# A change to a kernel

A Trainium2 kernel in Tile for eight cores. Each change is traced through the code before it is run; then its result is given, and at the end why.

## The inputs

From the reference program:

~~~python
D_MODEL = 1024
BATCH = 1
SEQ = 256
DEPTH = 2
GRID_W = 64
NA_HEADS = 4
NA_HEAD_DIM = 64
NA_KH = 8
NA_KW = 16
NA_QB = 16
MLA_HEADS = 4
MLA_Q_LORA = 256
MLA_KV_LORA = 128
MLA_NOPE = 64
MLA_ROPE = 32
MLA_V = 64
GQA_HEADS = 8
GQA_KV_HEADS = 2
GQA_HEAD_DIM = 64
N_BRANCHES = 3
FFN_HIDDEN = -(-8 * D_MODEL // (3 * 256)) * 256
Q_BLOCK = 128
ROPE_THETA = 10000.0
AXIAL_THETA = 10000.0
NORM_EPS = 1e-6
N_MOD = 6
kernel_name = "hybrid_na_mla_gqa_encoder"
_drawn_inputs = setup_float32
def setup_float32(seed: int = 0) -> dict:
    key = jax.random.key(0)
    ks = jax.random.split(key, 24)
    f32 = jnp.float32
    def w(k, shape, fan_in):
        return jax.random.normal(k, shape, f32) * fan_in ** -0.5
    def gain(k, shape):
        return 1.0 + 0.02 * jax.random.normal(k, shape, f32)
    L, D = DEPTH, D_MODEL
    return {
        "x": jax.random.normal(ks[0], (BATCH, SEQ, D), f32),
        "c": jax.random.normal(ks[1], (BATCH, D), f32),
        "ada_w": w(ks[2], (L, D, N_MOD * D), D),
        "ada_b": 0.02 * jax.random.normal(ks[3], (L, N_MOD * D), f32),
        "norm_mix_g": gain(ks[4], (L, D)),
        "norm_ffn_g": gain(ks[5], (L, D)),
        "w_in": w(ks[6], (L, D, _in_cols()), D),
        "na_rpb": 0.1 * jax.random.normal(ks[7], (L, NA_HEADS, 2 * NA_KH - 1, 2 * NA_KW - 1), f32),
        "mla_q_norm_g": gain(ks[8], (L, MLA_Q_LORA)),
        "mla_kv_norm_g": gain(ks[9], (L, MLA_KV_LORA)),
        "mla_w_uq": w(ks[10], (L, MLA_Q_LORA, MLA_HEADS * (MLA_NOPE + MLA_ROPE)), MLA_Q_LORA),
        "mla_w_ukv": w(ks[11], (L, MLA_KV_LORA, MLA_HEADS * (MLA_NOPE + MLA_V)), MLA_KV_LORA),
        "gqa_q_norm_g": gain(ks[12], (L, GQA_HEAD_DIM)),
        "gqa_k_norm_g": gain(ks[13], (L, GQA_HEAD_DIM)),
        "w_br_na": w(ks[14], (L, NA_HEADS * NA_HEAD_DIM, D), NA_HEADS * NA_HEAD_DIM),
        "w_br_mla": w(ks[15], (L, MLA_HEADS * MLA_V, D), MLA_HEADS * MLA_V),
        "w_br_gqa": w(ks[16], (L, GQA_HEADS * GQA_HEAD_DIM, D), GQA_HEADS * GQA_HEAD_DIM),
        "w_out": w(ks[17], (L, D, D), D),
        "ffn_w_gate_up": w(ks[18], (L, D, 2 * FFN_HIDDEN), D),
        "ffn_w_down": w(ks[19], (L, FFN_HIDDEN, D), FFN_HIDDEN),
        "final_norm_g": gain(ks[20], (D,)),
    }
def setup_float32(seed=0):
    import zlib
    import numpy as np
    out = dict(_drawn_inputs(seed))
    spreads = {}
    factors = {'norm_mix_g': 6.47,
     'norm_ffn_g': 3.02,
     'na_rpb': 4.574,
     'mla_q_norm_g': 8.0,
     'mla_kv_norm_g': 8.0,
     'gqa_q_norm_g': 8.0,
     'gqa_k_norm_g': 8.0,
     'final_norm_g': 2.969}
    for name, (base, spread) in spreads.items():
        noise = np.random.default_rng([zlib.crc32(name.encode()), seed]).standard_normal(out[name].shape)
        drawn = base * np.exp(spread * noise) if base else spread * noise
        out[name] = __import__('jax').numpy.asarray(drawn.astype(out[name].dtype))
    for name, factor in factors.items():
        out[name] = (out[name] * factor).astype(out[name].dtype)
    return out
def setup_inputs():
    return {k: jnp.asarray(v).astype(jnp.bfloat16) for k, v in setup_float32(0).items()}
~~~

## The kernel

This version passes the check below. Parts that the changes do not touch are left out, as marked.

~~~python
import numpy as np
import ml_dtypes
from concourse import mybir
import concourse.bass as bass
BF = mybir.dt.bfloat16
F16 = mybir.dt.float16
F32 = mybir.dt.float32
ACT = mybir.ActivationFunctionType
ALU = mybir.AluOpType
AX = mybir.AxisListType
ALL8 = ("core_a", "core_b", "hbm")
L, S, D = 2, 256, 1024
FH = 352
EPS = 1e-6
C_F, C_KR, C_KG, C_KN, C_QG, C_QN, C_VG, C_VN = 0, 48, 80, 144, 208, 336, 400, 464
WCOLS = 528
XS = 1.0 / 16
def input_shard_spec():
    return {
        "c": (None, ALL8),
        "ada_w": (None, ALL8, None),
        "w_br_na": (None, None, ALL8),
        "w_br_mla": (None, None, ALL8),
        "w_br_gqa": (None, None, ALL8),
        "w_out": (None, None, ALL8),
        "ffn_w_down": (None, None, ALL8),
    }
def _tables():
# ... lines 29 to 33 left out
    def group(pos):
        ang = (pos[:, None].astype(np.float32) * inv[None, :].astype(np.float32)).astype(np.float64)
        c, s = np.cos(ang), np.sin(ang)
        return np.concatenate([c, c], 1), np.concatenate([-s, s], 1)
# ... lines 38 to 60 left out
    m = np.tile(vflip, (2, 4)).astype(np.float32)
# ... lines 62 to 70 left out
def kernel(tc, ins, outs):
    nc = tc.nc
    ins = {k: v if isinstance(v, bass.AP) else v[:] for k, v in ins.items()}
# ... lines 74 to 80 left out
    with contextlib.ExitStack() as es:
        cp = es.enter_context(tc.sbuf_pool(name="cp", bufs=1))
        wk = es.enter_context(tc.sbuf_pool(name="wk", bufs=1))
        pp = es.enter_context(tc.psum_pool(name="pp", bufs=1))
        ET = mybir.EngineType
        es.enter_context(tc.manual_schedule(engines={ET.Activation, ET.PE, ET.DVE, ET.Pool, ET.SP}))
        def bank(i, shape, dt=F32, name="bk"):
            return pp.tile(shape, dt, name=name, tag=f"b{i}")
        def dma(out, in_, eng=None):
            in_ = in_ if isinstance(in_, bass.AP) else in_[:]
            (eng or sp).dma_start(out=out, in_=in_)
        def tables(name):
            act.preload_act_table_set(name)
        SILU, LNEXP = "silu_and_others", "natural_log_exp_and_others"
        xn = cp.tile([128, 2, D], BF, name="xn")
        tables(LNEXP)
        HC = (118, 117, 117)
        ccol = cp.tile([128, 1], BF, name="ccol")
        dma(ccol[:], ins["c"].rearrange("o d -> d o"))
        ij = cp.tile([128, 2, 128], BF, name="ij")
        adap = []
        def load_ada(l, q, eng=None):
            adap.append(cp.tile([128, 2048], BF, name=f"ada{l}{q}", tag="adap", bufs=5))
            n = 1024 if l + q == 0 else 512
            for o in range(0, 2048, n):
                dma(adap[-1][:, o:o + n], ins["ada_w"][l][:, 2048 * q + o:2048 * q + o + n], eng)
# ... lines 107 to 115 left out
        vec = cp.tile([128, 2, 128], BF, name="vec")
# ... lines 117 to 139 left out
        def pair(nm, shape, dt=F16):
            return [cp.tile(shape, dt, name=f"{nm}{l}") for l in range(L)]
        XW = 264
        mod0a = cp.tile([128, 9, 16], F32, name="mod0a")
        mod0b = cp.tile([128, 8, 32], F32, name="mod0b")
        mod1a = cp.tile([128, 8, 16], F32, name="mod1a")
        mod1b = cp.tile([128, 8, 32], F32, name="mod1b")
        both = lambda nm, shape: [cp.tile(shape, F16, name=nm)] * L
        fk = cp.tile([128, 256], F32, name="fk")
        fq = cp.tile([128, 2, 256], F32, name="fq")
# ... lines 150 to 153 left out
        h1 = [cp.tile([128, 8, (XW, 256)[u]], F16, name=f"h1{u}") for u in range(2)]
        sall = [cp.tile([8, 256], F32, name=f"sall{i}") for i in range(3)]
        stok = cp.tile([128, 8, 2], F32, name="stok")
        fin = cp.tile([128, 8, 2, 128], F16, name="fin")
        xo = cp.tile([128, 2, 128], BF, name="xo")
        shared = [mod0a, mod0b, mod1a, mod1b, fk, fq, oall[0], mall[0], xall[0]] + [a[0] for a in aall] + h1 + sall + [stok, fin]
        NS = 27
        cc = es.enter_context(tc.collective(
            replica_groups=[list(range(8))], shared_outs=[t[:] for t in shared], sems=NS))
        sem_i = iter(range(NS))
        gr = cp.tile([1, 2, L, 64], BF, name="gr")
        dma(gr[:, 0], ins["gqa_q_norm_g"].unsqueeze(0), pool_e)
        dma(gr[:, 1], ins["gqa_k_norm_g"].unsqueeze(0), pool_e)
        ones = cp.tile([128, 512], BF, name="ones")
        dve.memset(ones[:], 1.0)
        nones = cp.tile([1, 128], BF, name="nones")
        dve.memset(nones[:], -1.0)
        ones32 = cp.tile([128, 128], F32, name="ones32")
        dve.memset(ones32[:], 1.0)
        epst = cp.tile([128, 2], F32, name="epst")
        dve.memset(epst[:, 0:1], EPS)
        dve.memset(epst[:, 1:2], EPS * XS * XS)
        def warm(n, b=7):
            ps = bank(b, [128, 512])
            for _ in range(n):
                pe.matmul(ps[:], lhsT=ones[:, 0:128], rhs=ones[:], start=True, stop=True)
# ... lines 180 to 185 left out
        def load_attn(l, qs, part=("f", "k", "q"), eng=None, hk=hk):
            W = ins["w_in"][l].rearrange("(k p) f -> p k f", p=128)
            if wq[l] is None:
                wq[l] = cp.tile([128, 8, WCOLS], BF, name=f"wq{l}")
            w = wq[l]
            t2 = ins["w_in"][l][:, 1696:1952].rearrange("(k p) (t f) -> p k t f", p=128, t=2)
            for q in qs:
                ks = slice(4 * q, 4 * q + 4)
                if "k" in part:
                    if l:
                        dma(w[:, ks, C_KR:C_KR + 32], W[:, ks, 1152:1184], eng)
                    dma(w[:, ks, C_KG:C_KG + 64], t2[:, ks, 0, bass.ds(hk * 64, 64)], eng)
                if "f" in part:
                    dma(w[:, ks, C_F:C_F + 32], W[:, ks, bass.ds(spid * 32 + 768, 32)])
                    dma(w[:, ks, C_F + 32:C_F + 48], W[:, ks, bass.ds(spid * 16 + 1024, 16)])
                    dma(w[:, ks, C_KN:C_KN + 64], W[:, ks, bass.ds(h * 64 + 256, 64)])
                if "q" in part:
                    dma(w[:, ks, C_QN:C_QN + 64], W[:, ks, bass.ds(h * 64, 64)])
                    for s in range(1 + l):
                        k2 = slice(4 * q + 2 * s, 4 * q + 2 * s + 4 // (1 + l))
                        dma(w[:, k2, C_QG:C_QG + 128], W[:, k2, bass.ds(h * 128 + 1184, 128)])
        def load_v(l):
            W = ins["w_in"][l].rearrange("(k p) f -> p k f", p=128)
            t2 = ins["w_in"][l][:, 1696:1952].rearrange("(k p) (t f) -> p k t f", p=128, t=2)
            w = wq[l]
            for q in range(1 + l):
                ks = slice(4 * q, 4 * q + 4) if l else slice(0, 8)
                dma(w[:, ks, C_VG:C_VG + 64], t2[:, ks, 1, bass.ds(hk * 64, 64)])
                dma(w[:, ks, C_VN:C_VN + 64], W[:, ks, bass.ds(h * 64 + 512, 64)])
        def load_small(l, eng=None, h=h, hh=hh):
            rb[l] = cp.tile([128, 4, 64], BF, name=f"rb{l}")
            rp = ins["na_rpb"]
            for i in range(2):
                src = bass.AP(rp.tensor, l * 1860 + (5 - i) * 31 - 48,
                              [[465, 4], [62, 2], [1, 64], [31, 4], [1, 64]])
                dma(rb[l][64 * i:64 * i + 64],
                    src[bass.ds(h, 1), bass.ds(hh, 1)].rearrange("a b p r c -> (a b p) r c"), eng)
        def load_lat(l, h=h, eng=None):
            wukv[l] = cp.tile([128, 128], BF, name=f"wukv{l}")
            dma(wukv[l][:], ins["mla_w_ukv"][l][:, bass.ds(h * 128, 128)], eng)
            wuq[l] = cp.tile([128, 2, 96], BF, name=f"wuq{l}")
            wu = ins["mla_w_uq"][l].rearrange("(r a p) f -> a r p f", a=2, p=16)
            for a in range(2):
                dma(wuq[l][:, a], wu[a][:, :, bass.ds(h * 96, 96)], eng)
        def load_gate(l, bs=range(3)):
            if wgt[l] is None:
                wgt[l] = cp.tile([128, 8, 3, 128], BF, name=f"wgt{l}", tag="wgt")
            W = ins["w_in"][l].rearrange("(k p) f -> p k f", p=128)
            for b in bs:
                for q in range(2):
                    ks = slice(4 * q, 4 * q + 4)
                    dma(wgt[l][:, ks, b], W[:, ks, bass.ds(spid * 128 + (1952 + 1024 * b), 128)])
        def load_out(l):
            wbn[l] = cp.tile([128, 4, 128], BF, name=f"wbn{l}")
            dma(wbn[l][0:64], ins["w_br_na"][l].rearrange("(h p) f -> p h f", p=64))
            dma(wbn[l][64:128], ins["w_br_mla"][l].rearrange("(h p) f -> p h f", p=64))
            wbg[l] = cp.tile([128, 4, 128], BF, name=f"wbg{l}")
            wg_ = ins["w_br_gqa"][l].rearrange("(h p) f -> p h f", p=128)
            for q in range(2):
                dma(wbg[l][:, 2 * q:2 * q + 2], wg_[:, 2 * q:2 * q + 2])
            wo[l] = cp.tile([128, 8, 128], BF, name=f"wo{l}")
            w_ = ins["w_out"][l].rearrange("(k p) f -> p k f", p=128)
            for q in range(4):
                dma(wo[l][:, 2 * q:2 * q + 2], w_[:, 2 * q:2 * q + 2])
        def load_gu(l, qs):
            if wgu[l] is None:
                wgu[l] = cp.tile([128, 8, 2, FH], BF, name=f"wgu{l}", tag="wgu")
            W = ins["ffn_w_gate_up"][l].rearrange("(k p) f -> p k f", p=128)
            for gq in qs:
                g, q = gq // 4, gq % 4
                ks = slice(2 * q, 2 * q + 2)
                dma(wgu[l][:, ks, g], W[:, ks, bass.ds(spid * FH + 2816 * g, FH)])
        def load_down(l, qs=(0, 1, 2, 3, None), eng=None):
            if wdn[l] is None:
                wdn[l] = cp.tile([128, 8, 3, 128], BF, name=f"wdn{l}", tag="big3")
            wd = ins["ffn_w_down"][l].rearrange("(r q) f -> r q f", r=8)
            for q in qs:
                if q is None:
                    dma(wdn[l][117:118, :, 0], wd[:, 351:352].rearrange("r n f -> n r f"), eng)
                    continue
                rs_ = slice(2 * q, 2 * q + 2)
                dma(wdn[l][0:117, rs_].rearrange("p r c f -> p r (c f)"),
                    wd[rs_, 0:351].rearrange("r (n c) f -> n r (c f)", c=3), eng)
        nat = cp.tile([128, 2, 160], F32, name="nat")
# ... lines 270 to 272 left out
        mask = cp.tile([128, 2, 64], BF, name="mask")
# ... lines 274 to 277 left out
        trt = cp.tile([128, 128], F32, name="trt")
        dma(trt[64:128, :], tr_d[bass.ds(half, 1)].rearrange("o p c -> (o p) c"))
        dve.memset(trt[0:64, :], 1.0)
        holds = cp.tile([1, 16], F16, name="holds")
        holds32 = cp.tile([1, 16], F32, name="holds32")
        hold_i = iter(range(16))
        def hold(t):
            i = next(hold_i)
            dma(holds[:, i:i + 1] if t.dtype == F16 else holds32[:, i:i + 1], t)
        load_gate(0, range(1))
        def gather(dst, src, pat="R p f -> S p R f"):
            s = cc.sems[next(sem_i)]
            inc = cc.remote_dma_broadcast_einops(dst, src, remote_sem=s, repeat=pat)
            cc.wait_inc(s, inc, acquire=[dst])
        def gather_f(src):
            s = cc.sems[next(sem_i)]
            pat = "R p f -> S (R p) f"
            inc = cc.remote_dma_broadcast_einops(fk[:], src[32:48], remote_sem=s, repeat=pat)
            cc.wait_inc(s, inc, acquire=[fk[:]])
            s = cc.sems[next(sem_i)]
            inc = 0
            for a in range(2):
                inc += cc.remote_dma_broadcast_einops(fq[:, a], src[16 * a:16 * a + 16], remote_sem=s, repeat=pat)
            cc.wait_inc(s, inc, acquire=[fq[:]])
        def bc(ap_, shape):
            return ap_.broadcast_to(shape)
        def stt(out, in0, scalar, in1, op0, op1, eng=None, **kw):
            (eng or dve).scalar_tensor_tensor(out, in0, scalar, in1, op0, op1, **kw)
        flat = lambda a: a.rearrange("p a b -> p (a b)")
        sc = cp.tile([128, 4], F32, name="sc")
# ... lines 308 to 315 left out
        cs = cp.tile([128, 2], BF, name="cs")
# ... lines 317 to 319 left out
        id32 = cp.tile([128, 128], F32, name="id32")
        dve.tensor_copy(id32[:], ident)
        def mod_mm(ws, b, js=None, ps=None):
            n = 16 * len(ws)
            if ps is None:
                ps = bank(b, [128, n, 2])
            for j in js or range(n):
                pe.matmul(ps[:, j], lhsT=ws[j // 16][:, 128 * (j % 16):128 * (j % 16) + 128], rhs=cs[:],
                          start=True, stop=True)
            return ps
        def mod_send(ps, n, dst):
            m = wk.tile([128, n], F32, name=f"mp{n}")
            dve.tensor_reduce(out=m[:], in_=ps[:], axis=AX.X, op=ALU.add)
            gather(dst if isinstance(dst, bass.AP) else dst[:], m[:])
        mods = pair("mods", [128, 48], F32)
        def mod_sum(src, l, o, n):
            r_ = wk.tile([128, n], F32, name=f"mr{n}")
            dve.tensor_reduce(out=r_[:], in_=src[:].rearrange("p r f -> p f r"), axis=AX.X, op=ALU.add)
            b0 = rows["ada_b"] + 48 * l + o
            dve.tensor_tensor(mods[l][:, o:o + n], r_[:], vt[:, b0:b0 + n], ALU.add)
# ... lines 340 to 350 left out
        def prep_tab(l, b):
            tabs, muls = [], []
            for q in range(2):
# ... lines 354 to 356 left out
                def mm(o_, i_, sg):
                    pe.matmul(o_, lhsT=(ones, nones)[sg][0:1, 0:128], rhs=i_, start=True, stop=True)
# ... lines 359 to 369 left out
                t_ = cp.tile([128, 320], F32, name=f"tab{l}{q}")
                tabs.append(t_)
                eng = dve if l else pool_e
                if l == 0:
                    g_ = wk.tile([128, 320], F32, name=f"gain{q}", tag=("ra", "rbb")[q])
# ... lines 375 to 381 left out
        R0 = wk.tile([128, 256], F32, name="R0")
        ssx = cp.tile([128, 3], F32, name="ssx")
        junk = [wk.tile([128, D], BF, name="junk", tag=("P", "PT")[t]) for t in range(2)]
        act.activation(junk[0][:], xn[:, 0], ACT.Square, accum_out=ssx[:, 0:1])
        vps = [bank(2, [128, 128], BF), None]
        vt = cp.tile([128, 256], F32, name="vt")
# ... lines 388 to 399 left out
        lnx = wk.tile([128, 2], F32, name="lnx")
        tab_mul = prep_tab(0, 6)
        rt0 = cp.tile([128, 3], F32, name="rt0")
        def prep_w(l, part):
            if part == 0:
                wukvg[l] = cp.tile([128, 128], F32, name=f"wukvg{l}")
                r = rows["mkv"] + l
                pool_e.tensor_scalar(wukvg[l][:], wukv[l][:], vt[:, r:r + 1], None, ALU.mult)
                return
            wuqg[l] = cp.tile([128, 2, 128], F32, name=f"wuqg{l}")
            sc_ = 96.0 ** -0.5
            for k in range(2):
                g = vt[:, rows["mq"] + 2 * l + k:rows["mq"] + 2 * l + k + 1]
                pool_e.tensor_scalar(wuqg[l][:, k, 0:96], wuq[l][:, k], g, sc_, ALU.mult, ALU.mult)
                for p_ in range(2):
                    pool_e.tensor_copy(wuqg[l][:, k, 96 + 16 * p_:112 + 16 * p_],
                                       wuqg[l][:, k, 80 - 16 * p_:96 - 16 * p_])
        def prep_mask(l):
            e = pool_e if l else dve
            rbm[l] = cp.tile([128, 256], BF, name=f"rbm{l}")
            t_ = wk.tile([128, 256], BF, name="rbt")
            mk = lambda i: bc(mask[:, i].unsqueeze(1), [128, 4, 64])
            t3 = t_[:].rearrange("p (r c) -> p r c", r=4)
            e.tensor_tensor(t3, rb[l][:], mk(0), ALU.mult)
            e.tensor_tensor(rbm[l][:].rearrange("p (r c) -> p r c", r=4), t3, mk(1), ALU.add)
        load_small(0, pool_e, q_h, q_hh)
        id16 = cp.tile([128, 128], F16, name="id16")
# ... lines 427 to 429 left out
        A0 = cp.tile([128, 8], F32, name="A0")
        stt(A0[:], mods[0][:, 8:16], XS, vt[:, rows["mix"]:rows["mix"] + 8], ALU.mult, ALU.mult)
        h0 = [cp.tile([128, 8, (XW, 256)[u]], F16, name=f"h0{u}") for u in range(2)]
        sh16 = [cp.tile([128, 8], F16, name=f"sh{l}") for l in range(L)]
# ... lines 434 to 448 left out
        def own_cols_a():
            Aown[1][0] = cp.tile([128, 1], F32, name="Aown10")
            g0 = rows["mix"] + 8
            t_ = wk.tile([128, 8], F32, name="aown")
            stt(t_[:], mods[1][:, 8:16], 1.0, vt[:, g0:g0 + 8], ALU.add, ALU.mult)
            dve.tensor_scalar(Aown[1][0][:], t_[:, bass.ds(dpid, 1)], XS, None, ALU.mult)
        def own_cols(l, i):
            b = 24 * i
            if i == 1:
                Aown[l][i] = cp.tile([128, 1], F32, name=f"Aown{l}{i}")
                g0 = rows[("mix", "ffn")[i]] + 8 * l
                t_ = wk.tile([128, 8], F32, name="aown")
                stt(t_[:], mods[l][:, b + 8:b + 16], 1.0, vt[:, g0:g0 + 8], ALU.add, ALU.mult)
                dve.tensor_scalar(Aown[l][i][:], t_[:, bass.ds(dpid, 1)], XS, None, ALU.mult)
            gown[l][i] = cp.tile([128, 1], F32, name=f"gown{l}{i}")
            dve.tensor_scalar(gown[l][i][:], mods[l][:, b + 16:b + 24][:, bass.ds(dpid, 1)],
                              0.5 if i == 0 else 1.0, None, ALU.mult)
        dg32 = wk.tile([128, 2, 128], F32, name="dg32")
        dgu = wk.tile([128, 2, 2, 128], BF, name="dgu")
        btok = cp.tile([128, WCOLS], F32, name="btok")
        def attn_bias_rows():
            dve.tensor_copy(sh16[1][:], mods[1][:, 0:8])
            dve.tensor_scalar(h1[0][:, :, 256:257], mods[1][:, 0:8].unsqueeze(2), 0.5, None, ALU.mult)
        def ffn_bias(l):
            dve.tensor_copy(xall[l][:, :, 256:257], mods[l][:, 24:32].unsqueeze(2))
        def attn_bias_tok(l, a, n, b):
            ps = bank(b, [128, n])
            def mm(ks):
                for k in ks:
                    pe.matmul(ps[:], lhsT=bc(sh16[l][:, k:k + 1], [128, 128]), rhs=wq[l][:, k, a:a + n],
                              start=k == 0, stop=k == 7)
            return mm, lambda: (dve.tensor_copy if l else act.copy)(btok[:, a:a + n], ps[:])
        def rstd_mm(sa, b):
            ps = bank(b, [128, 256])
            pe.matmul(ps[:], lhsT=ones32[0:8, :], rhs=sa[:], start=True, stop=True)
            return ps
        def rstd_act(ps):
            l_ = wk.tile([128, 256], F32, name="lnr")
            act.activation(l_[:], ps[:], ACT.Ln, bias=epst[:, 1:2], scale=XS * XS / D)
            r_ = wk.tile([128, 256], F32, name="Rf", tag="Rf")
            act.activation(r_[:], l_[:], ACT.Exp, scale=-0.5)
            return r_
        def rstd_tile(sa, b):
            return rstd_act(rstd_mm(sa, b))
        def rstd_tok(sa, own, b):
            ps = bank(b, [128, 2])
            for t in range(2):
                pe.matmul(ps[:, t:t + 1], lhsT=sa[:, 128 * t:128 * t + 128], rhs=ones32[0:8, 0:1], start=True, stop=True)
            l_ = wk.tile([128, 2], F32, name="lnt")
            act.activation(l_[:], ps[:, 0:2], ACT.Ln, bias=epst[:, 1:2], scale=XS * XS / D)
            r_ = wk.tile([128, 3], F32, name="rtok")
            act.activation(r_[:, 0:2], l_[:], ACT.Exp, scale=-0.5)
            if own:
                dve.tensor_copy(r_[:, 2:3], r_[:, bass.ds(dhalf, 1)])
            return r_
        xres = cp.tile([128, 256], F32, name="xres")
        gfr = cp.tile([128, 128], BF, name="gfr")
        fg = ins["final_norm_g"]
        def attention(l, H, sa):
# ... lines 508 to 517 left out
            if l == 0:
                ma, ea = attn_bias_tok(0, 0, 144, 6)
            def hi_mm(k, i):
                pe.matmul(out[i][:], lhsT=lhs(0, k, i), rhs=w[:, k, cols[i]], start=k == 0, stop=False)
            def lo_mm(i, k):
                a, b = lo[i]
                pe.matmul(out[i][:, a:b], lhsT=lhs(1, k, i), rhs=w[:, k, cols[i].start + a:cols[i].start + b],
                          start=False, stop=k == 7)
# ... lines 526 to 533 left out
            def v_mm(t):
                nonlocal p_v
                if p_v is None:
                    p_v = bank(4, [128, 2, 128])
                for k in range(8):
                    pe.matmul(p_v[:, t], lhsT=H[0][:, k, chunk[t]], rhs=w[:, k, C_VG:C_VG + 128],
                              start=k == 0, stop=k == 7)
# ... lines 541 to 545 left out
            else:
# ... lines 547 to 552 left out
                act.copy(vt[:, 128:256], vps[1][:])
                mb, eb = attn_bias_tok(0, 208, 192, 7)
            def ev(out, in_, r, col):
                n = in_.shape[-1]
                stt(out, in_, rt[:, r:r + 1], btok[:, col:col + n], ALU.mult, ALU.add)
            def evs(out, in_, r):
                act.activation(out, in_, ACT.Copy, scale=rt[:, r:r + 1])
            T = wk.tile([128, 320], F32, name="T", tag="T")
            FT = wk.tile([128, 2, 48], F32, name="FT")
            Fs = wk.tile([48, 256], F32, name="Fs")
            K2 = wk.tile([128, 2, 128], F32, name="K2", tag="K2")
            KG = wk.tile([128, 2, 128], F32, name="KG", tag="KG")
            qn = wk.tile([128, 64], F32, name="qn")
            vv = wk.tile([128, 2, 128], F16, name="vv")
            st = wk.tile([128, 8], F32, name="st")
            rs = wk.tile([128, 8], F32, name="rs")
            rs2 = wk.tile([128, 4], F32, name="rs2")
            lnst = wk.tile([128, 8], F32, name="lnst")
            j1 = wk.tile([128, 256], F32, name="j1")
            j2 = wk.tile([128, 64], F32, name="j2")
            ra = wk.tile([128, 320], F32, name="ra", tag="ra")
            rbb = wk.tile([128, 320], F32, name="rbb", tag="rbb")
            v4 = lambda x, a, b: x[:, a:b].rearrange("p (g a b) -> p g a b", a=2, b=16)
            def rope_sin(a, b):
                for q in range(2):
                    pool_e.tensor_tensor(v4(rbb, a, b)[:, :, q], v4(T, a, b)[:, :, 1 - q], v4(sing[l], a, b)[:, :, q],
                                         ALU.mult)
            dve.memset(rs[:, 4:5], 1.0)
            ktmp = wk.tile([128, 2, 64], F32, name="ktmp")
# ... lines 582 to 640 left out
            GW = 257
            pgs = [None] * 3
            def gate_mm(b, ks=range(8)):
                if pgs[b] is None:
                    pgs[b] = bank((1, 7, 4)[b], [128, GW])
                for k in ks:
                    pe.matmul(pgs[b][:], lhsT=wgt[l][:, k, b], rhs=H[0][:, k, 0:GW], start=k == 0, stop=k == 7)
# ... lines 648 to 652 left out
            knT = wk.tile([64, 256], F32, name="knT", tag="knT")
            kfT = wk.tile([128, 256], F32, name="kfT", tag="kfT")
            kgT = wk.tile([128, 256], F32, name="kgT", tag="kgT")
            qfT = wk.tile([128, 128], F32, name="qfT")
            qnT = wk.tile([64, 128], F32, name="qnT")
            qgT = wk.tile([128, 128], F32, name="qgT")
# ... lines 659 to 672 left out
            qr = wk.tile([128, 128], F32, name="qr")
# ... lines 674 to 680 left out
            sqk = wk.tile([128, 256], F32, name="sqk")
            sqc = wk.tile([128, 2, 128], F32, name="sqc")
            ckvn = wk.tile([128, 256], F32, name="ckvn")
            RK = wk.tile([128, 256], F32, name="RK")
# ... lines 685 to 696 left out
            P = wk.tile([128, 4, 256], F16, name="P", tag="P")
            sums = wk.tile([128, 4], F32, name="sums")
            mx = wk.tile([128, 4], F32, name="mx")
            nb = wk.tile([128, 4], F32, name="nb")
            rsu = wk.tile([128, 4], F32, name="rsu")
            PT = wk.tile([128, 4, 2, 128], F16, name="PT", tag="PT")
            vm = wk.tile([128, 2, 64], F16, name="vm")
            def smax(i):
                rmax(i)
                rexp(i)
            def rmax(i):
                dve.tensor_reduce(out=mx[:, i:i + 1], in_=p_s[i], axis=AX.X, op=ALU.max)
                stt(nb[:, i:i + 1], mx[:, i:i + 1], -1.0, rs[:, 4 + i:5 + i], ALU.mult, ALU.mult)
            def rexp(i):
                act.activation(P[:, i], p_s[i], ACT.Exp, bias=nb[:, i:i + 1], scale=rs[:, 4 + i:5 + i],
                               accum_out=sums[:, i:i + 1])
            smax(0)
            def s_mm(i):
                pe.matmul(p_s[2 + i], lhsT=qgT[64 * i:64 * i + 64], rhs=kgT[64 * i:64 * i + 64], start=True, stop=True)
# ... lines 716 to 732 left out
            pool_e.tensor_tensor(ckvn[:], ckvT, RK[:], ALU.mult)
            for t in range(2):
                pool_e.tensor_scalar(dgu[:, 0, t], id32[:], rt[:, t:t + 1], None, ALU.mult)
                pool_e.tensor_scalar(dg32[:, t], id32[:], rt[:, t:t + 1], None, ALU.mult)
            pool_e.tensor_tensor(dgu[:, 1], dg32[:], dgu[:, 0], ALU.subtract)
            p_s1 = bank(0, [128, 256])
            p_s[1] = p_s1[:]
            pe.matmul(p_s1[:], lhsT=qfT[:], rhs=kfT[:], start=True, stop=True)
            v_mm(1)
            p_vmb = bank(7, [128, 2, 64])
            for t in range(2):
                pe.matmul(p_vmb[:, t], lhsT=ckvn[:, 128 * t:128 * t + 128], rhs=wukvg[l][:, 64:128],
                          start=True, stop=True)
            vb = wk.tile([128, 2], F32, name="vb")
            dve.memset(vb[:], 0.0)
            gate_mm(0)
            ps_r = bank(3, [128, 256])
            for u in range(2):
                pe.matmul(ps_r[:], lhsT=ones[:, 0:128], rhs=flat(dgu[:, u]), start=u == 0, stop=u == 1)
            p_pt = bank(2, [128, 2, 2, 128], F16)
            ppt = {0: p_pt[:, 0], 2: p_pt[:, 1]}
            for i, b_ in ((3, 6), (1, 0)):
                ppt[i] = bank(b_, [128, 2, 128], F16)
            def srec(i):
                dve.reciprocal(rsu[:, i:i + 1], sums[:, i:i + 1])
            def snorm(i):
                dve.tensor_scalar(P[:, i], P[:, i], rsu[:, i:i + 1], None, ALU.mult)
                for t in range(2):
                    pe.transpose(ppt[i][:, t, :], P[:, i, 128 * t:128 * t + 128], id16[:])
            smax(1)
            act.copy(vm[:], p_vmb[:])
            for t in range(2):
                evs(vv[:, t], p_v[:, t], t)
            for i in (0, 2, 3):
                srec(i)
                snorm(i)
            srec(1)
            snorm(1)
            p_vb = bank(4, [128, 2])
            for k in range(8):
                pe.matmul(p_vb[0:64, 0:1], lhsT=w[:, k, C_VN:C_VN + 64], rhs=sh16[l][:, k:k + 1], start=k == 0, stop=k == 7)
            for k in range(8):
                for a in range(2):
                    pe.matmul(p_vb[64 * a:64 * a + 64, 1:2], lhsT=w[:, k, C_VG:C_VG + 64], rhs=sh16[l][:, k:k + 1],
                              start=k == 0, stop=k == 7)
            act.copy(PT[:, 0:4:2], p_pt[:])
            dve.tensor_copy(PT[:, 3], ppt[3][:])
            dve.tensor_copy(PT[:, 1], ppt[1][:])
            act.copy(vb[:, 1:2], p_vb[:, 1:2])
            act.copy(vb[0:64, 0:1], p_vb[0:64, 0:1])
            p_o = bank(5, [128, 2, 128])
            V = [lambda t: vv[:, t, 64:128], lambda t: vm[:, t], lambda t: vv[:, t, 0:64], lambda t: vv[:, t, 0:64]]
            for i in (0, 2, 1, 3):
                for t in range(2):
                    pe.matmul(p_o[64 * (i % 2):64 * (i % 2) + 64, i // 2], lhsT=V[i](t), rhs=PT[:, i, t],
                              start=t == 0, stop=t == 1)
            oT = wk.tile([128, 2, 128], F16, name="oT")
            for a in range(2):
                dve.tensor_scalar(oT[:, a], p_o[:, a], vb[:, a:a + 1], None, ALU.add)
            gather(oall[l][:].rearrange("p r a b -> p r (a b)"), flat(oT[:]))
            R = R0
            dve.tensor_copy(R[:], ps_r[:])
            hold(oT[0:1, 0, 0:1])
            if l == 1:
                load_gu(1, range(6))
            if l == 0:
                load_ada(1, 0)
                load_lat(1)
                load_gu(0, range(2, 4))
                xps = bank(0, [128, 2, 128], BF)
                for t in range(2):
                    pe.transpose(xps[:, t], xo[:, t], ident)
                dve.tensor_copy(xres[:], flat(xps[:]))
            tables(SILU)
            gate_mm(1)
            gate_mm(2)
            ps_b = mod_mm(adap[1:3] if l == 0 else adap[4:6], 2)
            gb = wk.tile([128, 3], F32, name="gb")
            out = []
            for b in range(3):
                t_ = wk.tile([128, 256], F32, name=f"gate{b}")
                g_ = wk.tile([128, 256], F32, name="graw", bufs=2)
                dve.tensor_copy(gb[:, b:b + 1], pgs[b][:, 256:257])
                dve.tensor_tensor(g_[:], pgs[b][:, 0:256], R[:], ALU.mult)
                act.activation(t_[:], g_[:], ACT.Tanh, bias=gb[:, b:b + 1], scale=0.5)
                out.append(t_)
            mod_send(ps_b, 32, (mod0b, mod1b)[l])
            return out
        def pre_scale(a, l, i):
            xA = wk.tile([128, 256], F32, name="xA")
            gA = wk.tile([128, 1], F32, name="gA")
            dve.tensor_scalar(xA[:], xres[:], a, None, ALU.mult)
            dve.tensor_scalar(gA[:], gown[l][i][:], a, None, ALU.mult)
            return lambda out, ps: stt(out, ps, gA[:, 0:1], xA[:], ALU.mult, ALU.add)
        def add_res(l, i, ps):
            stt(xres[:], ps, gown[l][i][:, 0:1], xres[:], ALU.mult, ALU.add)
        def squares():
            sq = wk.tile([128, 256], F32, name="sq")
            act.activation(sq[:], xres[:], ACT.Square)
            ps = bank(6, [1, 256])
            pe.matmul(ps[:], lhsT=ones32[:, 0:1], rhs=sq[:], start=True, stop=True)
            row = wk.tile([1, 256], F32, name="ssrow", bufs=2)
            act.copy(row[:], ps[:])
            return row
        H, sa = h0, None
        for l in range(L):
            gt = attention(l, H, sa)
            O = oall[l]
            p_n, p_m, p_g = bank(2, [128, 256]), bank(3, [128, 256]), bank(5, [128, 256])
            for hd in range(4):
                pe.matmul(p_n[:], lhsT=wbn[l][0:64, hd], rhs=O[0:64, 2 * hd:2 * hd + 2, 0, :], start=hd == 0, stop=hd == 3)
                pe.matmul(p_m[:], lhsT=wbn[l][64:128, hd], rhs=O[64:128, 2 * hd:2 * hd + 2, 0, :], start=hd == 0, stop=hd == 3)
            for hd in range(4):
                pe.matmul(p_g[:], lhsT=wbg[l][:, hd], rhs=O[:, 2 * hd:2 * hd + 2, 1, :], start=hd == 0, stop=hd == 3)
            ms = []
            for b, p_ in enumerate((p_n, p_m, p_g)):
                m_ = wk.tile([128, 256], F16, name=f"mg{b}")
                stt(m_[:], gt[b][:], 1.0, p_[:], ALU.add, ALU.mult)
                ms.append(m_)
            m01 = wk.tile([128, 256], F16, name="m01")
            dve.tensor_tensor(m01[:], ms[0][:], ms[1][:], ALU.add)
            mg = wk.tile([128, 256], F16, name="mg")
            dve.tensor_tensor(mg[:], m01[:], ms[2][:], ALU.add)
            gather(mall[l][:], mg[:])
            tables(LNEXP)
            hold(mg[0:1, 0:1])
            if l == 0:
                load_gu(0, range(4, 8))
                mod_sum(mod0b, 0, 16, 32)
                own_cols(0, 0)
                own_cols(0, 1)
                ffn_bias(0)
                mod_send(mod_mm(adap[3:4], 0), 16, mod1a)
                warm(8)
            else:
                load_gu(1, range(6, 8))
                load_down(1, (0, 1))
                mod_sum(mod1b, 1, 16, 32)
                for i in range(2):
                    own_cols(1, i)
                ffn_bias(1)
                warm(11)
            scaled = pre_scale(Aown[l][1][:, 0:1], l, 0)
            p_y = bank(2, [128, 256])
            for r in range(8):
                pe.matmul(p_y[:], lhsT=wo[l][:, r], rhs=mall[l][:, r], start=r == 0, stop=r == 7)
            xa = wk.tile([128, 256], F16, name="xa")
            scaled(xa[:], p_y[:])
            gather(xall[l][:, :, 0:256], xa[:])
            hold(xa[0:1, 0:1])
            if l == 0:
                load_attn(1, range(2), ("f", "k"))
                load_attn(1, range(1), ("q",))
            add_res(l, 0, p_y[:])
            warm(3)
            row = squares()
            gather(sall[2 * l][:], row[:], "R p f -> S (R p) f")
            if l == 0:
                load_down(0, eng=act)
            else:
                load_down(1, (2, 3, None), eng=act)
            if l == 0:
                for mul in prep_tab(1, 4):
                    mul()
                mod_sum(mod1a, 1, 0, 16)
                own_cols_a()
                attn_bias_rows()
                warm(5)
            else:
                warm(3)
            X = xall[l]
            R = None
            bk = ((0, 1), (2, 5), (0, 1))
            p_d = bank(3, [128, 256])
            for c in range(3):
                n = HC[c]
                pg, pu = bank(bk[c][0], [128, 257]), bank(bk[c][1], [128, 257])
                bgu = wk.tile([128, 2], F32, name="bgu", bufs=3)
                for p_, g in ((pg, 0), (pu, 1)):
                    for k in range(8):
                        pe.matmul(p_[0:n], lhsT=wgu[l][:, k, g, c::3], rhs=X[:, k, 0:257], start=k == 0, stop=k == 7)
                        if k == 5 and R is None:
                            R = rstd_tile(sall[2 * l], 4)
                            tables(SILU)
                tg = wk.tile([128, 256], F32, name="tg", tag=("kfT", "knT", "kgT")[c])
                dve.tensor_copy(bgu[0:n, 0:1], pg[0:n, 256:257])
                dve.tensor_tensor(tg[0:n], pg[0:n, 0:256], R[0:n], ALU.mult)
                sl = wk.tile([128, 256], F32, name="sl", bufs=2)
                act.activation(sl[0:n], tg[0:n], ACT.Silu, bias=bgu[0:n, 0:1])
                tu = wk.tile([128, 256], F32, name="tu", tag=("T", "ra", "rbb")[c])
                dve.tensor_copy(bgu[0:n, 1:2], pu[0:n, 256:257])
                dve.tensor_tensor(tu[0:n], pu[0:n, 0:256], R[0:n], ALU.mult)
                a_ = wk.tile([128, 256], F16, name=f"act{c}")
                stt(a_[0:n], tu[0:n], bgu[0:n, 1:2], sl[0:n], ALU.add, ALU.mult)
                gather(aall[c][l][0:n], a_[0:n])
            tables(LNEXP)
            if l == 0:
                hold(a_[0:1, 0:1])
                load_attn(1, range(1, 2), ("q",))
                load_small(1)
                m2, e2 = attn_bias_tok(1, 0, 400, 2)
                m2(range(4))
            def down(c):
                n = HC[c]
                for r in range(8):
                    pe.matmul(p_d[:], lhsT=wdn[l][0:n, r, c], rhs=aall[c][l][0:n, r],
                              start=c == 0 and r == 0, stop=c == 2 and r == 7)
            down(0)
            down(1)
            warm(3)
            if l == 0:
                scaled = pre_scale(Aown[1][0][:, 0:1], l, 1)
            down(2)
            if l == 0:
                xs = wk.tile([128, 2, 256], F16, name="xs")
                A1 = Aown[1][0][:, 0:1]
                scaled(xs[:, 0], p_d[:])
                gather(h1[0][:, :, 0:256], xs[:, 0])
                add_res(0, 1, p_d[:])
                stt(xs[:, 1], xres[:], A1, xs[:, 0], ALU.mult, ALU.subtract)
                hold(xs[0:1, 1, 0:1])
                load_v(1)
                load_gate(1, range(1))
                m2(range(4, 8))
                row = squares()
                gather(sall[1][:], row[:], "R p f -> S (R p) f")
                gather(h1[1][:], xs[:, 1])
                prep_w(1, 0)
                prep_w(1, 1)
                prep_mask(1)
                e2()
                H, sa = h1, sall[1]
        xh = wk.tile([128, 256], F16, name="xh")
        stt(xh[:], p_d[:], gown[1][1][:, 0:1], xres[:], ALU.mult, ALU.add)
        p_f = [bank(i, [128, 128], F16) for i in range(2)]
        sst = wk.tile([128, 2], F32, name="sst")
        yf = wk.tile([128, 2, 128], F16, name="yf")
        jf = wk.tile([128, 128], F32, name="jf")
        for t in range(2):
            pe.transpose(p_f[t][:], xh[:, 128 * t:128 * t + 128], id16[:])
        act.activation(jf[:], p_f[0][:], ACT.Square, accum_out=sst[:, 0:1])
        dve.tensor_tensor(yf[:, 1], p_f[1][:], gfr[:], ALU.mult)
        act.activation(jf[:], p_f[1][:], ACT.Square, accum_out=sst[:, 1:2])
        dve.tensor_tensor(yf[:, 0], p_f[0][:], gfr[:], ALU.mult)
        gather(stok[:], sst[:])
        gather(fin[:].rearrange("p r t f -> p r (t f)"), flat(yf[:]))
        ssum = wk.tile([128, 2], F32, name="ssum")
        dve.tensor_reduce(out=ssum[:], in_=stok[:].rearrange("p r t -> p t r"), axis=AX.X, op=ALU.add)
        rt = wk.tile([128, 2], F32, name="rtf")
        act.activation(ssum[:], ssum[:], ACT.Ln, bias=epst[:, 0:1], scale=1.0 / D)
        act.activation(rt[:], ssum[:], ACT.Exp, scale=-0.5)
        obs = [wk.tile([128, 8, 128], BF, name=f"ob{t}", tag=("P", "PT")[t]) for t in range(2)]
        for t, c in ((0, 0), (0, 4), (1, 0)):
            n = 8 if t else 4
            dve.tensor_scalar(obs[t][:, c:c + n], fin[:, c:c + n, t], rt[:, t:t + 1], None, ALU.mult)
            dma(outs[0][0][128 * t:128 * t + 128, 128 * c:128 * (c + n)],
                obs[t][:, c:c + n].rearrange("p r f -> p (r f)"), act if t else sp)
~~~

## The check

Each version is built for the chip and then run in the instruction-level simulator with its race detector on. The run must end, and the outputs must be finite and agree with the reference within bounds. A version can fail by a data race, a semaphore race, a deadlock, NaN or inf, wrong values, a read of memory that it has not written, or a refusal by the build. The simulator fills memory that was never written with NaN and refuses most reads of bytes that still belong to an earlier tile. Tile gives a tile its slot at its first write; tiles of one tag take their slots in the order in which the code first writes them, while other ready work may be reordered; a deadlock over slots is found when the kernel is built.

## Change 1, to the kernel above

~~~diff
--- before.py
+++ after.py
@@ -930,7 +930,7 @@
                 hold(a_[0:1, 0:1])
                 load_attn(1, range(1, 2), ("q",))
                 load_small(1)
-                m2, e2 = attn_bias_tok(1, 0, 400, 2)
+                m2, e2 = attn_bias_tok(1, 0, 400, 4)
                 m2(range(4))
             def down(c):
                 n = HC[c]
@@ -953,10 +953,10 @@
                 hold(xs[0:1, 1, 0:1])
                 load_v(1)
                 load_gate(1, range(1))
+                row = squares()
                 m2(range(4, 8))
-                row = squares()
+                gather(h1[1][:], xs[:, 1])
                 gather(sall[1][:], row[:], "R p f -> S (R p) f")
-                gather(h1[1][:], xs[:, 1])
                 prep_w(1, 0)
                 prep_w(1, 1)
                 prep_mask(1)
~~~

### Trace

1. Diff, in order.
 - Hunk 1: `attn_bias_tok(1, 0, 400, 4)` moves the layer-1 bias group from PSUM tag b2 to b4. Shape stays [128, 400] F32; `wq[1]`, `sh16[1]` and `btok[:, 0:400]` are the operands.
 - Hunk 2a: `row = squares()` (tiles `sq`, `ssrow`, bank 6) now precedes `m2(range(4, 8))`.
 - Hunk 2b: `gather(h1[1][:], xs[:, 1])` now precedes the gather of `row` into `sall[1]`, so the two draw each other's entry from `sem_i`.

2. Size. 400 F32 columns are 1600 bytes, under the 2 KiB bank, and each matmul writes those 400 columns only. It fits.

3. Who held b4 before? In the FFN of l = 0, `R = rstd_tile(sall[2 * l], 4)` at c = 0, k = 5 takes `bank(4, [128, 256])`; its only reader is the `Ln` in `rstd_act`. `R` itself is the SBUF tile `Rf`. Could `m2(range(4))` overwrite the sums before the `Ln` reads them? The tag has one slot, so the new tile's first write, at k = 0, waits for that reader. The `Ln` waits on `sall[0]`, which was gathered earlier, and on a PE matmul already issued; nothing it needs lies behind `m2`. No cycle.

4. Who writes b4 while the group is open? Code from `m2(range(4))` to `e2()`: `down(0)`, `down(1)` write `p_d` in bank 3; `warm(3)` writes bank 7; `down(2)` bank 3; `squares()` bank 6; then `m2(range(4, 8))`. `pre_scale`, `add_res` and the `stt` touch SBUF and `p_d`. `prep_w` and `prep_mask` use Pool on SBUF. None asks for bank 4.

5. Accumulation. k = 0 starts, 1 to 3 add, then 4 to 7 add and k = 7 stops. Does a `start=True` in between clear the bits? The Trainium skill's PSUM page gives the zero region as the one 2 KiB bank on the quadrants written. The starts between are in banks 7 and 6 and cannot reach bank 4; `p_d`, open over the same stretch, started in bank 3 before the c loop and is equally untouched. The sums survive.

6. After the group. `e2()` for l = 1 is `dve.tensor_copy` of `ps` into `btok`. `attention(1, ...)` is called later and takes b4 for `p_v`, `pgs[2]` and `p_vb`; some of its earlier bank choices are left out. Any such tile is written after `e2` in code order and waits for that copy. Does the copy wait on anything later? It needs only `m2`, earlier on PE, and earlier DVE work. Bank 2 just loses one occupant.

7. `squares()` moved. It reads `xres`, written by `add_res(0, 1, p_d[:])`, still above it. ACT squares, PE contracts into [1, 256], ACT copies to `row`. Bank 6 and `sq` have their earlier users before this point, and `ssrow` has two buffers: l = 0 uses two, l = 1 takes the first again. On PE the contraction now sits ahead of the four `m2` matmuls; it waits for the ACT square, which waits on DVE's `add_res`. Neither needs `m2(range(4, 8))`. Closed.

8. Operands of the last four `m2` trips: `wq[1][:, 4..7, 0:400]`. The f and k parts came from `load_attn(1, range(2), ...)`, and the q columns for k 4 to 7 from `load_attn(1, range(1, 2), ("q",))`, all above. `sh16[1]` came from `attn_bias_rows()`. Every byte has its writer.

9. Gather order. Can a wait on one semaphore be met by the other transfer? Each `gather` takes `next(sem_i)` once and uses it for both send and `wait_inc`. Every core runs the same order, so the swap is identical on all eight; the count of gathers is unchanged against `NS = 27`. Sources: `xs[:, 1]` is written by the `stt` above, `row` by `squares()`. If a wait blocks the issuing queue, each core still sends its `h1[1]` before waiting for the others', and that send needs nothing from `sall[1]`. No ring of waits.

10. Remote overwrite. Could a peer run ahead into buffers still in use? `h1[1]` and `sall[1]` receive one gather each. The layer-1 reuse of `oall`, `mall`, `xall` still follows receipt of `h1[0]` from every core, produced from `p_d`, downstream of the layer-0 reads of those buffers. The swap does not weaken that chain.

11. Weighing. The riskiest new access is the k = 0 write into bank 4 after `rstd_tile`; the tag's single slot, released by the `Ln`, orders it, and steps 4 to 6 find no other user in the open stretch. The gather swap is symmetric and has its sources ready. Forecast: the version passes, with altered timing only.

Verdict before the run: it passes the check (chance of passing: 91 in 100).

### Result

The version passed the check.

## Why change 1 passed

A near version deadlocked:

~~~text
concourse.bass_interp.DeadlockException: Deadlock detected!
Tile bk_1072 (needed by I-1073, InstMatmult from kernel.py::179) is waiting for a slot of tag 'b7' of pool 'pp' (bufs=1); all of that tag's slots are held by bk_1051.
If the tiles on a line above must be live at the same time, raise bufs= for their tag or give some of them another tag.
Core 0, ins I-1074, InstMatmult from kernel.py::179 deadlocked waiting for instruction I-1073, InstMatmult from kernel.py::179 to start in instruction I-1074
Core 0, ins I-1075, InstMatmult from kernel.py::179 deadlocked waiting for instruction I-1074, InstMatmult from kernel.py::179 to start in instruction I-1075
[cut]
~~~

From that version to this one:

~~~diff
--- before.py
+++ after.py
@@ -931,5 +931,5 @@
                 load_attn(1, range(1, 2), ("q",))
                 load_small(1)
-                m2, e2 = attn_bias_tok(1, 0, 400, 7)
+                m2, e2 = attn_bias_tok(1, 0, 400, 4)
                 m2(range(4))
             def down(c):
~~~

The deciding rule is in the message: a new tile of a tag waits until the slot is free, and the PSUM pool has `bufs=1`. `m2(range(4))` opens the bias tile, but its slot is free only after `m2(range(4, 8))` and the copy in `e2()`. Between those calls PE runs `warm(3)`, whose `def warm(n, b=7)` asks for `bank(7, ...)`.

In the near version the bias tile also sat in b7. The message says tile bk_1072 waits for b7, held by bk_1051. It names line 179, which is the matmul in `warm`, so bk_1072 is the warm tile; only the bias tile's bank differs between the two versions, so bk_1051 is the bias tile. The queued I-1074 and I-1075 wait behind I-1073. `manual_schedule` lists PE, so PE issues in code order, and there the four matmuls that would finish the bias tile also lie behind `warm(3)`, so the slot could never be released.

With `attn_bias_tok(1, 0, 400, 4)` nothing printed in that stretch asks for b4: `down` writes `p_d` in bank 3, `warm(3)` bank 7 and `squares()` bank 6. The earlier b4 tile, from `rstd_tile(sall[2 * l], 4)`, is released by the `Ln` in `rstd_act`, whose inputs precede `m2`. The later b4 tiles of `attention(1, ...)` come after `e2()`.

The moved `squares()` needs only `xres` after `add_res`. The swapped gathers change place alike on every core, and `cc.wait_inc` holds no engine.

On a chip. No chip run of this version is shown, and a pass in the simulator leaves that open.

The trace in hindsight. Step 4 decided it by listing the banks asked for while the bias tile is open; steps 3 and 6 close the users before and after.

Step 5 is false in two places. "The starts between are in banks 7 and 6" omits bank 3: `down(0)` runs after `m2(range(4))` and starts with `start=c == 0 and r == 0`. "started in bank 3 before the c loop" is also wrong: only `p_d = bank(3, [128, 256])` stands there, and the first matmul into it is in `down(0)`. The conclusion holds, since bank 3 is not bank 4.

The pass settles, for the simulator, the moved `squares()` and the gather swap. Step 6 left the unprinted bank choices of `attention` open; the build found no slot deadlock there.

To carry over. When an accumulation group split across other PE work is moved to another PSUM tag with one buffer, list every tile of that tag first written between its first matmul and its final read, helper defaults such as `b=7` included.
